# A change to a kernel

A Trainium2 kernel in Tile for eight cores. Each change is traced through the code before it is run; then its result is given, and at the end why.

## The inputs

From the reference program:

~~~python
D_MODEL = 1024
BATCH = 1
SEQ = 2048
DEPTH = 2
CHUNK = 64
HEAD_DIM = 64
ROPE_THETA = 10000.0
EPS = 1e-6
NEG_INF = -1e30
A_Q_HEADS = 8
A_KV_HEADS = 2
A_WINDOW = 128
A_WIN_CHUNKS = A_WINDOW // CHUNK
B_HEADS = 8
B_PREV_CHUNKS = 8
B_MAX_REL = 128
C_HEADS = 8
C_V_DIM = 2 * HEAD_DIM
Q_BLOCK = 128
A_Q = A_Q_HEADS * HEAD_DIM
A_KV = A_KV_HEADS * HEAD_DIM
A_W = A_Q
B_W = B_HEADS * HEAD_DIM
EVEN_IN = A_Q + 2 * A_KV + A_W + 4 * B_W
EVEN_MIX = A_W + B_W
C_QK = C_HEADS * 2 * HEAD_DIM
C_W = C_HEADS * C_V_DIM
ODD_IN = 2 * C_QK + 2 * C_W
N_EVEN = (DEPTH + 1) // 2
N_ODD = DEPTH // 2
EVEN_SIZES = (A_Q, A_KV, A_KV, A_W, B_W, B_W, B_W, B_W)
kernel_name = "chunk_causal_hybrid_swa_relbias_diffattn"
_drawn_inputs = setup_float32
def setup_float32(seed: int = 0) -> dict:
    key = jax.random.key(0)
    ks = jax.random.split(key, 24)
    f32 = jnp.float32
    def gain(k, shape):
        return jnp.ones(shape, f32) + 0.02 * jax.random.normal(k, shape, f32)
    return {
        "x": jax.random.normal(ks[0], (BATCH, SEQ, D_MODEL), f32),
        "ev_norm": gain(ks[1], (N_EVEN, D_MODEL)),
        "ev_w_in": jax.random.normal(ks[2], (N_EVEN, D_MODEL, EVEN_IN), f32) * D_MODEL ** -0.5,
        "ev_w_out": jax.random.normal(ks[3], (N_EVEN, EVEN_MIX, D_MODEL), f32) * EVEN_MIX ** -0.5,
        "ev_a_q_norm": gain(ks[4], (N_EVEN, HEAD_DIM)),
        "ev_a_k_norm": gain(ks[5], (N_EVEN, HEAD_DIM)),
        "ev_a_sinks": jax.random.normal(ks[6], (N_EVEN, A_Q_HEADS), f32),
        "ev_b_q_norm": gain(ks[7], (N_EVEN, HEAD_DIM)),
        "ev_b_k_norm": gain(ks[8], (N_EVEN, HEAD_DIM)),
        "ev_b_rel_bias": 0.5 * jax.random.normal(ks[9], (N_EVEN, B_HEADS, 2 * B_MAX_REL + 1), f32),
        "od_norm": gain(ks[10], (N_ODD, D_MODEL)),
        "od_w_in": jax.random.normal(ks[11], (N_ODD, D_MODEL, ODD_IN), f32) * D_MODEL ** -0.5,
        "od_w_out": jax.random.normal(ks[12], (N_ODD, C_W, D_MODEL), f32) * C_W ** -0.5,
        "od_q_norm": gain(ks[13], (N_ODD, HEAD_DIM)),
        "od_k_norm": gain(ks[14], (N_ODD, HEAD_DIM)),
        "od_lambda_q1": 0.1 * jax.random.normal(ks[15], (N_ODD, HEAD_DIM), f32),
        "od_lambda_k1": 0.1 * jax.random.normal(ks[16], (N_ODD, HEAD_DIM), f32),
        "od_lambda_q2": 0.1 * jax.random.normal(ks[17], (N_ODD, HEAD_DIM), f32),
        "od_lambda_k2": 0.1 * jax.random.normal(ks[18], (N_ODD, HEAD_DIM), f32),
        "od_subln": gain(ks[19], (N_ODD, C_V_DIM)),
    }
def setup_float32(seed=0):
    import zlib
    import numpy as np
    out = dict(_drawn_inputs(seed))
    spreads = {}
    factors = {'ev_norm': 8.0,
     'ev_a_q_norm': 8.0,
     'ev_a_k_norm': 8.0,
     'ev_a_sinks': 8.0,
     'ev_b_q_norm': 8.0,
     'ev_b_k_norm': 8.0,
     'ev_b_rel_bias': 2.875,
     'od_norm': 3.695,
     'od_q_norm': 7.012,
     'od_k_norm': 7.223,
     'od_lambda_q1': 2.692,
     'od_lambda_k1': 3.707,
     'od_lambda_q2': 2.876,
     'od_lambda_k2': 5.849,
     'od_subln': 8.0}
    for name, (base, spread) in spreads.items():
        noise = np.random.default_rng([zlib.crc32(name.encode()), seed]).standard_normal(out[name].shape)
        drawn = base * np.exp(spread * noise) if base else spread * noise
        out[name] = __import__('jax').numpy.asarray(drawn.astype(out[name].dtype))
    for name, factor in factors.items():
        out[name] = (out[name] * factor).astype(out[name].dtype)
    return out
def setup_inputs():
    return {k: jnp.asarray(v).astype(jnp.bfloat16) for k, v in setup_float32(0).items()}
~~~

## The kernel

This version passes the check below.

~~~python
import math
import numpy as np
import concourse.bass as bass
import concourse.tile as tile
from concourse import mybir
from concourse.masks import make_identity
F32 = mybir.dt.float32
F16 = mybir.dt.float16
BF16 = mybir.dt.bfloat16
ACT = mybir.ActivationFunctionType
ALU = mybir.AluOpType
AX = mybir.AxisListType
S, D, P, NT = 2048, 1024, 128, 16
EPS = 1e-6
BIG = 60000.0
GROUPS = [list(range(8))]
EVEN_OFF = dict(aq=0, ak=512, av=640, ag=768, bq=1280, bk=1792, bv=2304, bg=2816)
def input_shard_spec():
    eight = ("core_a", "core_b", "hbm")
    return {
        "ev_a_sinks": (None, eight),
        "ev_b_rel_bias": (None, eight, None),
    }
def _tables():
    inv = 1.0 / (10000.0 ** (np.arange(0, 64, 2, dtype=np.float32) / np.float32(64)))
    ang = np.arange(S, dtype=np.float32)[:, None] * inv[None, :].astype(np.float32)
    cos, sin = np.cos(ang).astype(np.float32), np.sin(ang).astype(np.float32)
    tok = lambda a: np.ascontiguousarray(a.reshape(NT, P, 32).transpose(1, 0, 2))
    ch = np.arange(S) // 64
    oh16 = (ch[None, :] % 16 == np.arange(16)[:, None]).astype(np.float32)
    oh32 = (ch[None, :] == np.arange(32)[:, None]).astype(np.float32)
    qa = np.zeros((16, S), np.float32)
    qb = np.zeros((32, S), np.float32)
    for t in range(NT):
        for cq in (2 * t, 2 * t + 1):
            cols = slice(cq * 64, cq * 64 + 64)
            okA = {(cq - j) % 16 for j in range(3)}
            okB = {(cq - j) % 16 for j in range(9)}
            for j in range(16):
                qa[j, cols] = 0.0 if j in okA else -BIG
                qb[j, cols] = 0.0 if j in okB else -BIG
            for c in range(2 * t - 8, 2 * t - 2):
                qb[16 + c % 16, cols] = 1.0
    qc = np.where(np.arange(32)[:, None] <= ch[None, :], 0.0, -BIG).astype(np.float32)
    auxA = np.stack([qa, oh16 * BIG], 1)
    auxB = np.stack([qb, np.concatenate([oh16 * BIG, oh16], 0)], 1)
    auxC = np.zeros((64, 2, S), np.float32)
    auxC[0, 1] = 1.0
    auxC[1:33] = np.stack([qc, oh32 * BIG], 1)
    return tok(cos), tok(sin), auxA.astype(np.float16), auxB.astype(np.float16), auxC.astype(np.float16)
def kernel(tc, ins, outs):
    nc = tc.nc
    out = outs[0]
    cos_np, sin_np, auxA_np, auxB_np, auxC_np = _tables()
    cos_d = nc.inline_tensor(cos_np, name="cos_tab")
    sin_d = nc.inline_tensor(sin_np, name="sin_tab")
    auxA_d = nc.inline_tensor(auxA_np, name="aux_a")
    auxB_d = nc.inline_tensor(auxB_np, name="aux_b")
    auxC_d = nc.inline_tensor(auxC_np, name="aux_c")
    lam_init = 0.8 - 0.6 * math.exp(-0.3)
    V, A, G, PE = nc.vector, nc.scalar, nc.gpsimd, nc.tensor
    pid = nc.partition_id()
    from contextlib import ExitStack
    with ExitStack() as es:
        es.enter_context(nc.allow_non_contiguous_dma(reason="small gathers"))
        es.enter_context(nc.allow_low_precision(reason="fp16 operands"))
        cst = es.enter_context(tc.tile_pool(name="cst", bufs=1))
        wk = es.enter_context(tc.tile_pool(name="wk", bufs=3))
        sm = es.enter_context(tc.tile_pool(name="sm", bufs=6))
        l1s = ExitStack()
        l1p = l1s.enter_context(tc.tile_pool(name="l1p", bufs=1))
        es.enter_context(tc.manual_schedule(engines={mybir.EngineType.PE, mybir.EngineType.Activation, mybir.EngineType.DVE, mybir.EngineType.Pool}))
        xo = cst.tile([P, 2, D], BF16, name="xo")
        nc.sync.dma_start(out=xo[:, 0, :], in_=ins["x"][0, bass.ds(pid * 128, 128), :])
        g1 = cst.tile([P, D], BF16, name="g1", tag="gd")
        A.dma_start(out=g1[:], in_=ins["ev_norm"][0].partition_broadcast(P))
        nc.sync.dma_start(out=xo[:, 1, :], in_=ins["x"][0, bass.ds(pid * 128 + 1024, 128), :])
        mhalf = cst.tile([P, 4], F32, name="mhalf")
        V.memset(mhalf[:], -0.5)
        warm = cst.tile([P, 1], F32, name="warm")
        A.activation(warm[:], mhalf[:, 0:1], ACT.Exp)
        QKa = l1p.tile([P, 2, S], F16, name="QKa")
        QKb = l1p.tile([P, 2, S], F16, name="QKb")
        V.memset(QKa[64:128], 0.0)
        V.memset(QKb[0:64], 0.0)
        rt2 = []
        def bload(ap1d, n, name):
            t = cst.tile([P, n], BF16, name=name)
            nc.sync.dma_start(out=t[:], in_=ap1d.partition_broadcast(P))
            return t
        gaq = bload(ins["ev_a_q_norm"][0], 64, "gaq")
        gak = bload(ins["ev_a_k_norm"][0], 64, "gak")
        gbq = bload(ins["ev_b_q_norm"][0], 64, "gbq")
        gbk = bload(ins["ev_b_k_norm"][0], 64, "gbk")
        gq2 = bload(ins["od_q_norm"][0], 64, "gq2")
        gk2 = bload(ins["od_k_norm"][0], 64, "gk2")
        cosT = cst.tile([P, NT, 32], F32, name="cosT", tag="yr0")
        sinT = cst.tile([P, NT, 32], F32, name="sinT", tag="yr1")
        nc.sync.dma_start(out=cosT[:], in_=cos_d[:])
        nc.sync.dma_start(out=sinT[:], in_=sin_d[:])
        w1 = cst.tile([P, 8, 512], BF16, name="w1")
        w1v = ins["ev_w_in"][0].rearrange("(k p) n -> p k n", p=P)
        kvh = (pid // 4) * 64
        hq = pid * 64
        secs = [("aq", hq), ("bq", hq), ("ak", kvh), ("bk", hq), ("av", kvh), ("bv", hq), ("ag", hq), ("bg", hq)]
        for j, (nm, off) in enumerate(secs):
            nc.sync.dma_start(out=w1[:, :, j * 64:(j + 1) * 64], in_=w1v[:, :, bass.ds(off + EVEN_OFF[nm], 64)])
        idb = cst.tile([P, P], BF16, name="idb")
        make_identity(nc, idb[:])
        idh = cst.tile([P, P], F16, name="idh")
        V.tensor_copy(idh[:], idb[:])
        QK2 = cst.tile([P, 2, 2, S], F16, name="QK2")
        hT = [cst.tile([P, 1024], F16, name=f"hT{h}") for h in range(2)]
        yT = [cst.tile([P, 8, 128], F16, name=f"yT{h}") for h in range(2)]
        x2 = cst.tile([P, 2, D], F32, name="x2")
        def rms_scale(dst, ssq, inv_n, eps, n):
            t = sm.tile([P, n], F32, name="rms_t", tag=f"rms{n}")
            V.tensor_scalar(t[:], ssq, inv_n, eps, ALU.mult, ALU.add)
            G.tensor_tensor(dst, t[:], mhalf[:, 0:n], ALU.pow)
        def a2a(src, dst):
            with tc.collective(replica_groups=GROUPS, shared_outs=[dst[:]], sems=1) as cc:
                (recv,) = cc.sems
                inc = cc.remote_dma_broadcast_einops(dst[:], src[:], remote_sem=recv, rearrange="R p S c -> S p R c")
                cc.wait_inc(recv, inc, acquire=[dst[:]])
        def gather(src, dst):
            with tc.collective(replica_groups=GROUPS, shared_outs=[dst[:]], sems=1) as cc:
                (recv,) = cc.sems
                inc = cc.remote_dma_broadcast_einops(dst[:], src[:], remote_sem=recv, repeat="R p f -> S p R f")
                cc.wait_inc(recv, inc, acquire=[dst[:]])
        pst = ExitStack()
        ps_ = pst.enter_context(tc.tile_pool(name="ps1", bufs=1, space=bass.MemoryType.PSUM))
        class PS:
            def tile(self, shape, dt, name=None, tag=None):
                tag = tag or name
                return ps_.tile(shape, dt, name=name, tag=tag, bufs={"pj": 2, "S": 2}.get(tag, 1))
        ps = PS()
        hn = {}
        nsq = {}
        def power(h, n):
            if n == 0:
                nsq[h] = (wk.tile([P, D], F16, name="h16", bufs=1), sm.tile([P, 2], F32, name="ss4"))
            h16, ss = nsq[h]
            c = slice(n * 512, (n + 1) * 512)
            A.activation(h16[:, c], x2[:, h, c], ACT.Square, accum_out=ss[:, n:n + 1])
        def norm_a(h):
            h16, ss = nsq[h]
            st_ = sm.tile([P, 1], F32, name="ss2")
            V.tensor_tensor(st_[:], ss[:, 0:1], ss[:, 1:2], ALU.add)
            rs = sm.tile([P, 1], F32, name="rs2")
            rms_scale(rs[:], st_[:], 1.0 / D, EPS, 1)
            hn[h] = (h16, rs)
        def norm_b(src, gain, h):
            h16, rs = hn[h]
            for n in range(2):
                c = slice(n * 512, (n + 1) * 512)
                V.scalar_tensor_tensor(h16[:, c], src[:, c], rs[:], gain[:, c], ALU.mult, ALU.mult)
            hn[h] = h16
        def spread(h, dst, tag="pt", copy=A.copy):
            h16 = hn[h]
            th = ps.tile([P, 8, P], F16, name="thp", tag=tag)
            for k in range(8):
                PE.transpose(th[:, k, :], h16[:, k * P:(k + 1) * P], idh[:])
            for n in range(2):
                copy(hT[h][:, n * 512:(n + 1) * 512], th[:, 4 * n:4 * n + 4].rearrange("p k c -> p (k c)"))
            gather(hT[h], dst)
        hA1 = [cst.tile([P, 8, 1024], F16, name=f"hB{h}", tag=f"xh{h}") for h in range(2)]
        rs0 = []
        for h in range(2):
            ss = sm.tile([P, 1], F32, name="ss2")
            A.activation(hT[h][:], xo[:, h, :], ACT.Square, accum_out=ss[:])
            rs0.append(sm.tile([P, 1], F32, name="rs2"))
            rms_scale(rs0[h][:], ss[:], 1.0 / D, EPS, 1)
        for h in range(2):
            h16 = wk.tile([P, D], F16, name="h16", bufs=1)
            th = ps.tile([P, 8, P], F16, name="thp", tag=("pt", "x")[h])
            for n in range(2):
                c = slice(n * 512, (n + 1) * 512)
                V.scalar_tensor_tensor(h16[:, c], xo[:, h, c], rs0[h][:], g1[:, c], ALU.mult, ALU.mult)
                for k in range(4 * n, 4 * n + 4):
                    PE.transpose(th[:, k, :], h16[:, k * P:(k + 1) * P], idh[:])
                A.copy(hT[h][:, c], th[:, 4 * n:4 * n + 4].rearrange("p k c -> p (k c)"))
            gather(hT[h], hA1[h])
            if h == 0:
                V.memset(QKa[64:65, 0, 0:1], 0.0)
                V.memset(QKb[0:1, 0, 0:1], 0.0)
        nc.sync.dma_start(out=QKa[64:80], in_=auxA_d[:])
        nc.sync.dma_start(out=QKb[0:32], in_=auxB_d[:])
        rel = ins["ev_b_rel_bias"]
        T = nc.dram_tensor("rel_ext", [1, 384], BF16)
        r1 = rel[0, 0:1, :]
        nc.sync.dma_start(out=T[0:1, 0:256], in_=r1[:, 1:257])
        nc.sync.dma_start(out=T[0, 256:383].unsqueeze(1), in_=r1[0, 256:257].partition_broadcast(127))
        biasn = l1p.tile([P, 256], BF16, name="biasn")
        hk = l1p.tile([P, 256], BF16, name="hk")
        cfb = cst.tile([P, 1], BF16, name="cfb")
        V.memset(cfb[:], 1.0)
        nc.sync.dma_start(out=cfb[16:32], in_=r1[0, 256:257].partition_broadcast(16))
        sinkb = cst.tile([P, 1], BF16, name="sinkb")
        nc.sync.dma_start(out=sinkb[:], in_=ins["ev_a_sinks"][0].partition_broadcast(P))
        nc.sync.dma_start(out=hk[:], in_=bass.AP(T[:].tensor, 0, [[1, P], [1, 256]]))
        def rope_tables(gq, gk, nm, pool):
            g = cst.tile([P, 2, 64], F32, name="gt" + nm)
            gn = cst.tile([P, 2, 64], F32, name="gn" + nm)
            V.tensor_scalar(g[:, 0, :], gq[:], 0.125, None, ALU.mult)
            V.tensor_copy(g[:, 1, :], gk[:])
            V.tensor_scalar(gn[:, :, 0:32], g[:, :, 32:64], -1.0, None, ALU.mult)
            V.tensor_copy(gn[:, :, 32:64], g[:, :, 0:32])
            c = pool.tile([P, NT, 2, 64], F32, name="C" + nm)
            s = pool.tile([P, NT, 2, 64], F32, name="Sn" + nm)
            def piece(j, n):
                tab, gg, dst = ((cosT, g, c), (sinT, gn, s))[n]
                V.tensor_tensor(
                    dst[:, :, j, :].rearrange("p t (h d) -> p t h d", h=2),
                    tab[:].unsqueeze(2).to_broadcast([P, NT, 2, 32]),
                    gg[:, j, :].rearrange("p (h d) -> p h d", h=2).unsqueeze(1).to_broadcast([P, NT, 2, 32]),
                    ALU.mult)
            return c, s, [lambda j=j, n=n: piece(j, n) for j in range(2) for n in range(2)]
        C1, S1, pieces = rope_tables(gaq, gak, "1", l1p)
        rt2.extend(rope_tables(gq2, gk2, "2", cst))
        for f in pieces + rt2[2]:
            f()
        gb = cst.tile([P, 2, 64], F32, name="gb")
        V.tensor_scalar(gb[:, 0, :], gbq[:], 0.125, None, ALU.mult)
        V.tensor_copy(gb[:, 1, :], gbk[:])
        sink = cst.tile([P, 1], F32, name="sink")
        nsk = cst.tile([P, 2], F32, name="nsk")
        def biases():
            V.tensor_scalar(QKb[0:32, 0, :], QKb[0:32, 0, :], cfb[0:32], None, ALU.mult)
            V.tensor_copy(biasn[:], hk[:, ::-1])
            V.tensor_copy(sink[:], sinkb[:])
            V.memset(nsk[:], 3.0e38)
            V.tensor_scalar(nsk[:, 0:1], sinkb[:], -1.0, None, ALU.mult)
        w2 = cst.tile([P, 8, 512], BF16, name="w2")
        wo1 = cst.tile([P, 8, D], BF16, name="wo1", tag="wo")
        g2 = cst.tile([P, D], BF16, name="g2", tag="gd")
        sub = cst.tile([P, 1], BF16, name="sub")
        subs = cst.tile([P, 1], F32, name="subs")
        nlam = cst.tile([P, 1], F32, name="nlam")
        lqs = [cst.tile([P, 64], BF16, name="l" + n) for n in ("q1", "k1", "q2", "k2")]
        def late_loads():
            for t, n in zip(lqs, ("q1", "k1", "q2", "k2")):
                nc.sync.dma_start(out=t[:], in_=ins["od_lambda_" + n][0].partition_broadcast(P))
            nc.sync.dma_start(out=sub[:], in_=ins["od_subln"][0].rearrange("(p o) -> p o", o=1))
            V.memset(wo1[:, 0, 0:1], 0.0)
            for h in range(2):
                nc.sync.dma_start(out=wo1[h * 64:h * 64 + 64],
                                  in_=ins["ev_w_out"][0, h * 512:h * 512 + 512, :].rearrange("(r p) n -> p r n", p=64))
            nc.sync.dma_start(out=g2[:], in_=ins["od_norm"][0].partition_broadcast(P))
            w2v = ins["od_w_in"][0].rearrange("(k p) n -> p k n", p=P)
            for j in range(4):
                nc.sync.dma_start(out=w2[:, :, j * 128:(j + 1) * 128], in_=w2v[:, :, bass.ds(pid * 128 + j * 1024, 128)])
            for m in range(2):
                nc.sync.dma_start(out=QK2[64 - 64 * m:128 - 64 * m, m], in_=auxC_d[:])
        lsum = cst.tile([P, 2], F32, name="lsum")
        lexp = cst.tile([P, 2], F32, name="lexp")
        ltmp = cst.tile([P, 2, 64], F32, name="ltmp")
        def lambdas(n):
            if n == 0:
                G.tensor_scalar(subs[:], sub[:], 0.5 * (1.0 - lam_init), None, ALU.mult)
                for j in range(2):
                    G.tensor_tensor(ltmp[:, j], lqs[2 * j][:], lqs[2 * j + 1][:], ALU.mult)
            elif n == 1:
                for j in range(2):
                    A.activation(ltmp[:, j], ltmp[:, j], ACT.Copy, accum_out=lsum[:, j:j + 1])
                A.activation(lexp[:], lsum[:], ACT.Exp)
            else:
                G.tensor_tensor(nlam[:], lexp[:, 1:2], lexp[:, 0:1], ALU.subtract)
                G.tensor_scalar(nlam[:], nlam[:], -lam_init, None, ALU.add)
        yr = []
        V1 = l1p.tile([P, NT, 128], F16, name="V1")
        V2 = cst.tile([P, NT, 130], F16, name="V2")
        V.memset(V2[:, :, 128:130], 1.0)
        SG = cst.tile([P, NT, 128], F16, name="SG")
        hA = [cst.tile([P, 8, 1024], F16, name=f"hA{h}", tag=f"xh{h}") for h in range(2)]
        def qk_norm(pj, eps):
            sq = wk.tile([P, 256], F32, name="sq", bufs=2)
            A.activation(sq[:], pj[:, 0:256], ACT.Square)
            ss = sm.tile([P, 4], F32, name="ss")
            V.tensor_reduce(ss[:], sq[:].rearrange("p (g d) -> p g d", g=4), AX.X, ALU.add)
            rs = sm.tile([P, 4], F32, name="rs")
            rms_scale(rs[:], ss[:], 1.0 / 64, eps, 4)
            qn = wk.tile([P, 4, 64], F32, name="qn", bufs=2)
            V.tensor_tensor(qn[:], pj[:, 0:256].rearrange("p (g d) -> p g d", g=4),
                            rs[:].unsqueeze(2).to_broadcast([P, 4, 64]), ALU.mult)
            return qn
        def put_qk(ps, qk16, dlo, dhi, t):
            tq = ps.tile([P, 2, P], F16, name="tq", tag="x")
            for j in range(2):
                PE.transpose(tq[:, j, :], qk16[:, j * 128:(j + 1) * 128], idh[:])
            c = slice(t * P, (t + 1) * P)
            V.tensor_copy(dlo[0:64, :, c], tq[0:64])
            A.copy(dhi[64:128, :, c], tq[64:128])
        st = {}
        dr = {}
        def live(t):
            return 0 <= t < NT
        def project1(t, ks):
            if not live(t):
                return
            if ks[0] == 0:
                st[t] = dict(pj=ps.tile([P, 512], F32, name="pj"))
            pj = st[t]["pj"]
            for k in ks:
                PE.matmul(pj[:], hA1[t // 8][:, t % 8, k * P:(k + 1) * P], w1[:, k, :], start=(k == 0), stop=(k == 7))
        def squares1(t):
            if not live(t):
                return
            d = st[t]
            d["sq"] = wk.tile([P, 256], F32, name="sq", bufs=2)
            A.activation(d["sq"][:], d["pj"][:, 0:256], ACT.Square)
        def gates1(t):
            if not live(t):
                return
            d = st[t]
            A.activation(V1[:, t, :], d["pj"][:, 256:384], ACT.Copy, scale=0.5)
            d["th"] = wk.tile([P, 128], F32, name="th", bufs=2)
            A.activation(d["th"][:], d["pj"][:, 384:512], ACT.Tanh, scale=0.5)
            ss = sm.tile([P, 4], F32, name="ss")
            V.tensor_reduce(ss[:], d["sq"][:].rearrange("p (g d) -> p g d", g=4), AX.X, ALU.add)
            d["rs"] = sm.tile([P, 4], F32, name="rs")
            rms_scale(d["rs"][:], ss[:], 1.0 / 64, EPS, 4)
        def swish1(t):
            if not live(t):
                return
            d = st[t]
            d["sg"] = wk.tile([P, 128], F32, name="sg", bufs=6)
            V.scalar_tensor_tensor(d["sg"][:], d["th"][:], 1.0, d["pj"][:, 384:512], ALU.add, ALU.mult)
        def rotate1(t):
            if not live(t):
                return
            d = st[t]
            qn = wk.tile([P, 4, 64], F32, name="qn", bufs=2)
            V.tensor_tensor(qn[:], d["pj"][:, 0:256].rearrange("p (g d) -> p g d", g=4),
                            d["rs"][:].unsqueeze(2).to_broadcast([P, 4, 64]), ALU.mult)
            qk16 = wk.tile([P, 2, 2, 64], F16, name="qk16")
            q4 = qn[:].rearrange("p (a b) d -> p a b d", a=2)
            G.tensor_tensor(qk16[:, :, 1, :], q4[:, :, 1, :], gb[:], ALU.mult)
            t1 = wk.tile([P, 2, 64], F32, name="t1", bufs=2)
            t2 = wk.tile([P, 2, 64], F32, name="t2", bufs=2)
            G.tensor_tensor(t1[:], q4[:, :, 0, :], C1[:, t], ALU.mult)
            for h in range(2):
                G.tensor_tensor(t2[:, :, h * 32:h * 32 + 32], q4[:, :, 0, 32 - h * 32:64 - h * 32],
                                S1[:, t, :, h * 32:h * 32 + 32], ALU.mult)
            G.tensor_tensor(qk16[:, :, 0, :], t1[:], t2[:], ALU.add)
            d["qk"] = qk16
        def turn1(t):
            if live(t):
                put_qk(ps, st[t]["qk"][:].rearrange("p a b d -> p (a b d)"), QKa, QKb, t)
        def geom1(t):
            n0 = max(0, t - 1)
            nn = (t + 1 - n0) * P
            f0 = max(0, t - 4)
            nf = max(0, (t - 1 - f0)) * P
            return n0, nn, f0, nf, 256 - nn, 512 - nn, 512 + nf
        def score1(t):
            if not live(t):
                return
            n0, nn, f0, nf, a0, b0, b1 = geom1(t)
            Sx = ps.tile([P, 1024], F32, name="Sx", tag="S")
            q = slice(t * P, (t + 1) * P)
            PE.matmul(Sx[:, a0:256], QKa[:, 0, q], QKa[:, 1, n0 * P:(t + 1) * P], start=True, stop=True)
            PE.matmul(Sx[:, b0:512], QKb[:, 0, q], QKb[:, 1, n0 * P:(t + 1) * P], start=True, stop=False)
            PE.matmul(Sx[:, b0:512], idb[:], biasn[:, 256 - nn:256], start=False, stop=True)
            if nf:
                PE.matmul(Sx[:, 512:b1], QKb[:, 0, q], QKb[:, 1, f0 * P:f0 * P + nf], start=True, stop=True)
            st[t]["S"] = Sx
        def peaks1(t):
            if not live(t):
                return
            n0, nn, f0, nf, a0, b0, b1 = geom1(t)
            Sx = st[t]["S"]
            nm = sm.tile([P, 2], F32, name="nm")
            V.tensor_reduce(nm[:, 0:1], Sx[:, a0:256], AX.X, ALU.max, negate=True)
            V.tensor_reduce(nm[:, 1:2], Sx[:, b0:b1], AX.X, ALU.max, negate=True)
            V.tensor_tensor(nm[:], nm[:], nsk[:], ALU.min)
            st[t]["nm"] = nm
        def exps1(t):
            if not live(t):
                return
            n0, nn, f0, nf, a0, b0, b1 = geom1(t)
            d = st[t]
            Sx, nm = d["S"], d["nm"]
            d["p"] = p = wk.tile([P, 1024], F16, name="p1", bufs=2)
            d["l"] = l = sm.tile([P, 2], F32, name="l")
            d["es"] = es = sm.tile([P, 1], F32, name="es")
            A.activation(p[:, a0:256], Sx[:, a0:256], ACT.Exp, bias=nm[:, 0:1], accum_out=l[:, 0:1])
            A.activation(p[:, b0:b1], Sx[:, b0:b1], ACT.Exp, bias=nm[:, 1:2], accum_out=l[:, 1:2])
            A.activation(es[:], sink[:], ACT.Exp, bias=nm[:, 0:1])
        def sums1(t):
            if not live(t):
                return
            d = st[t]
            V.tensor_tensor(d["l"][:, 0:1], d["l"][:, 0:1], d["es"][:], ALU.add)
            d["r"] = sm.tile([P, 2], F32, name="r")
            V.reciprocal(d["r"][:], d["l"][:])
        def flip1(t, tag="pt"):
            if not live(t):
                return
            n0, nn, f0, nf, a0, b0, b1 = geom1(t)
            d = st[t]
            cols = [a0 + i * P for i in range(nn // P)] + [b0 + i * P for i in range(nn // P)] + [512 + i * P for i in range(nf // P)]
            d["pt"] = ps.tile([P, 8, P], F16, name="pt", tag=tag)
            for i, c in enumerate(cols):
                PE.transpose(d["pt"][:, i, :], d["p"][:, c:c + P], idh[:])
        def land1(t):
            if not live(t) or "pts" in st[t]:
                return
            n0, nn, f0, nf, a0, b0, b1 = geom1(t)
            n = 2 * (nn // P) + nf // P
            d = st[t]
            d["pts"] = wk.tile([P, 8, P], F16, name="pts", bufs=2)
            A.copy(d["pts"][:, 0:n, :], d["pt"][:, 0:n, :])
        def mix1(t, tag="x"):
            if not live(t):
                return
            n0, nn, f0, nf, a0, b0, b1 = geom1(t)
            d = st[t]
            kts = [n0 + i for i in range(nn // P)] * 2 + [f0 + i for i in range(nf // P)]
            na, n = nn // P, len(kts)
            o = ps.tile([P, 128], F32, name="o", tag=tag)
            for i in range(n):
                lo = 0 if i < na else 64
                PE.matmul(o[:, lo:lo + 64], d["pts"][:, i, :], V1[:, kts[i], lo:lo + 64],
                          start=(i == 0 or i == na), stop=(i == na - 1 or i == n - 1))
            d["y"] = y = wk.tile([P, 128], F16, name="y1")
            for j in range(2):
                c = slice(j * 64, j * 64 + 64)
                V.scalar_tensor_tensor(y[:, c], o[:, c], d["r"][:, j:j + 1], d["sg"][:, c], ALU.mult, ALU.mult)
        def tail1(t):
            if not live(t):
                return
            y = st.pop(t)["y"]
            ty = ps.tile([P, P], F16, name="ty", tag="x")
            PE.transpose(ty[:], y[:], idh[:])
            dr[t] = ty
        def drop1(t):
            if live(t):
                (A.copy if t < 11 else V.tensor_copy)(yT[t // 8][:, t % 8, :], dr.pop(t)[:])
        pos = {}
        def out1(h, n, tag):
            pos[h, n] = po = ps.tile([P, 512], F32, name="po", tag=tag)
            c = slice(n * 512, (n + 1) * 512)
            for k in range(8):
                PE.matmul(po[:], yr[h][:, k, :], wo1[:, k, c], start=(k == 0), stop=(k == 7))
        def add1(h, n):
            c = slice(n * 512, (n + 1) * 512)
            V.tensor_tensor(x2[:, h, c], pos.pop((h, n))[:], xo[:, h, c], ALU.add)
        EARLY = 2
        def project2(t, ks):
            if not live(t):
                return
            if ks[0] == 0:
                if t < EARLY:
                    st[t] = dict(pj=ps.tile([P, 1024], F32, name="Sx", tag="S"))
                else:
                    st[t] = dict(pj=ps.tile([P, 512], F32, name="pj", tag=("pj", "pj", "pt")[(t - EARLY) % 3] if t < 8 else "S"))
            pj = st[t]["pj"]
            for k in ks:
                PE.matmul(pj[:, 0:512], hA[t // 8][:, t % 8, k * P:(k + 1) * P], w2[:, k, :], start=(k == 0), stop=(k == 7))
        def gates2(t):
            if not live(t):
                return
            d = st[t]
            sq = wk.tile([P, 256], F32, name="sq", bufs=2)
            A.activation(sq[:], d["pj"][:, 0:256], ACT.Square)
            A.copy(V2[:, t, 0:128], d["pj"][:, 256:384])
            th = wk.tile([P, 128], F32, name="th", bufs=2)
            A.activation(th[:], d["pj"][:, 384:512], ACT.Tanh, scale=0.5)
            ss = sm.tile([P, 4], F32, name="ss")
            V.tensor_reduce(ss[:], sq[:].rearrange("p (g d) -> p g d", g=4), AX.X, ALU.add)
            d["rs"] = sm.tile([P, 4], F32, name="rs")
            rms_scale(d["rs"][:], ss[:], 1.0 / 64, EPS, 4)
            V.scalar_tensor_tensor(SG[:, t, :], th[:], 1.0, d["pj"][:, 384:512], ALU.add, ALU.mult)
        def rotate2(t):
            if t not in st or "qk" in st[t]:
                return
            C2, S2, _ = rt2
            d = st[t]
            qn = wk.tile([P, 4, 64], F32, name="qn", bufs=2)
            V.tensor_tensor(qn[:], d["pj"][:, 0:256].rearrange("p (g d) -> p g d", g=4),
                            d["rs"][:].unsqueeze(2).to_broadcast([P, 4, 64]), ALU.mult)
            q4 = qn[:].rearrange("p (a b) d -> p a b d", a=2)
            t1 = wk.tile([P, 2, 2, 64], F16, name="u1", bufs=3)
            t2 = wk.tile([P, 2, 2, 64], F16, name="u2", bufs=3)
            bc = lambda a, n: a.unsqueeze(2).to_broadcast([P, 2, 2, n])
            for hh, E in ((0, G), (1, V)):
                E.tensor_tensor(t2[:, :, :, hh * 32:hh * 32 + 32], q4[:, :, :, 32 - hh * 32:64 - hh * 32],
                                bc(S2[:, t, :, hh * 32:hh * 32 + 32], 32), ALU.mult)
            V.tensor_tensor(t1[:], q4, bc(C2[:, t], 64), ALU.mult)
            d["qk"] = (t1, t2)
        def turn2(t):
            if t not in st or "qk" not in st[t]:
                return
            qk16 = st.pop(t)["qk"]
            turned.add(t)
            tq = ps.tile([P, 2, P], F32, name="tq", tag="x" if t < 5 else "pj")
            for j in range(2):
                for n in range(2):
                    PE.matmul(tq[:, j, :], qk16[n][:, j].rearrange("p b d -> p (b d)"), idh[:], start=(n == 0), stop=(n == 1))
            c = slice(t * P, (t + 1) * P)
            for m in range(2):
                A.copy(QK2[m * 64:m * 64 + 64, m, :, c], tq[m * 64:m * 64 + 64])
        def regain(h, n, tag):
            out1(h, n, tag)
            add1(h, n)
        def step1(s):
            drop1(s - 6)
            land1(s - 5)
            gates1(s - 1)
            project1(s, (0, 1, 2))
            if s == 13:
                yr.extend(cst.tile([P, 8, 128], F16, name=f"yr{h}", tag=f"yr{h}") for h in range(2))
                a2a(yT[0], yr[0])
            sums1(s - 5)
            turn1(s - 2)
            swish1(s - 1)
            exps1(s - 4)
            project1(s, (3, 4))
            score1(s - 3)
            rotate1(s - 1)
            mix1(s - 5)
            peaks1(s - 3)
            if s == 14:
                for n in range(2):
                    regain(0, n, ("S", "x")[n])
                    power(0, n)
                norm_a(0)
            if s == 15:
                norm_b(x2[:, 0, :], g2, 0)
            project1(s, (5, 6, 7))
            squares1(s)
            flip1(s - 4)
            tail1(s - 5)
            if s == 1:
                biases()
                late_loads()
            if 4 <= s <= 6:
                lambdas(s - 4)
        def flush1(s):
            if s == NT:
                drop1(s - 6)
            if s > NT + 1:
                land1(s - 5)
            exps1(s - 4)
            if s == NT:
                gates1(s - 1)
                turn1(s - 2)
                score1(s - 3)
                land1(s - 5)
                peaks1(s - 3)
                swish1(s - 1)
                sums1(s - 5)
                spread(0, hA[0], "x", V.tensor_copy)
                rotate1(s - 1)
                flip1(s - 4)
                mix1(s - 5, "pj")
                score1(s - 2)
                peaks1(s - 2)
                return
            if s == NT + 1:
                land1(s - 5)
            if s == NT + 2:
                turn1(s - 3)
                score1(s - 3)
                peaks1(s - 3)
            flip1(s - 4, ("pt", "pj")[s % 2])
            sums1(s - 5)
            tail1(s - 6)
            drop1(s - 6)
            mix1(s - 5, "pj")
        turned = set()
        def step2(s_, between=None):
            project2(s_, (0, 1, 2, 3, 4, 5, 6))
            turn2(s_ - (3 if s_ < 8 else 2))
            project2(s_, (7,))
            gates2(s_)
            if s_ < 8:
                rotate2(s_ - 1)
            if between:
                between()
            if s_ >= 8:
                rotate2(s_)
        for s_ in range(NT):
            step1(s_)
        for s_ in range(NT, NT + 4):
            flush1(s_)
        land1(NT - 1)
        tail1(NT - 2)
        sums1(NT - 1)
        drop1(NT - 2)
        mix1(NT - 1, "pj")
        project2(0, (0, 1))
        tail1(NT - 1)
        drop1(NT - 1)
        a2a(yT[1], yr[1])
        project2(0, (2, 3, 4, 5, 6, 7))
        gates2(0)
        project2(1, tuple(range(8)))
        gates2(1)
        for s_ in range(EARLY):
            rotate2(s_)
        pst.close()
        l1s.close()
        ps2_ = es.enter_context(tc.tile_pool(name="ps2", bufs=1, space=bass.MemoryType.PSUM, reuse_waits="tile"))
        class PS2:
            def tile(self, shape, dt, name=None, tag=None):
                tag = tag or name
                return ps2_.tile(shape, dt, name=name, tag=tag, bufs={"S": 4, "pj": 2}.get(tag, 1))
        ps = PS2()
        for s_ in range(EARLY, 3):
            step2(s_)
        for n in range(2):
            regain(1, n, "S")
            power(1, n)
        norm_a(1)
        wo2 = cst.tile([P, 8, D], BF16, name="wo2", tag="wo")
        nc.sync.dma_start(out=wo2[:], in_=ins["od_w_out"][0].rearrange("(r p) n -> p r n", p=P))
        l2p = es.enter_context(tc.tile_pool(name="l2p", bufs=1, reuse_waits="tile"))
        wc = es.enter_context(tc.tile_pool(name="wc", bufs=2, reuse_waits="tile"))
        yT2 = [l2p.tile([P, 8, 128], F16, name=f"zT{h}") for h in range(2)]
        yr2 = [l2p.tile([P, 8, 128], F16, name=f"zr{h}") for h in range(2)]
        fin = [l2p.tile([P, D], BF16, name=f"fin{h}") for h in range(2)]
        s2 = {}
        def unit_list(i):
            return [(i, k0, min(i + 1, k0 + 4)) for k0 in range(0, i + 1, 4)]
        def score2(i, k0):
            d = s2.setdefault(i, {})
            k1 = min(i + 1, k0 + 4)
            w, wo = (k1 - k0) * P, (min(k1, i) - k0) * P
            n = i // 4 + 1
            q = slice(i * P, (i + 1) * P)
            if k0 == 0:
                d["nm16"] = sm.tile([P, 2], F16, name="nm16")
                if n > 1:
                    d["nm"] = sm.tile([P, 2, 4], F32, name="nm2")
            Sx = [ps.tile([P, 512], F32, name="Sa", tag="S") for m in range(2)]
            if wo:
                for m in range(2):
                    r = slice(m * 64, m * 64 + 64)
                    PE.matmul(Sx[m][:, 0:wo], QK2[r, m, 0, q], QK2[r, m, 1, k0 * P:k0 * P + wo], start=True, stop=True)
            if w > wo:
                for m in range(2):
                    PE.matmul(Sx[m][:, wo:w], QK2[:, m, 0, q], QK2[:, m, 1, q], start=True, stop=True)
            for m in range(2):
                dst = d["nm"][:, m, k0 // 4:k0 // 4 + 1] if n > 1 else d["nm16"][:, m:m + 1]
                V.tensor_reduce(dst, Sx[m][:, 0:w], AX.X, ALU.max, negate=True)
            if k1 == i + 1 and n > 1:
                V.tensor_reduce(d["nm16"][:], d["nm"][:, :, 0:n], AX.X, ALU.min)
        def seat2(i):
            d = s2[i]
            row = ps.tile([P, 2, P], F32, name="row", tag="S")
            for m in range(2):
                PE.matmul(row[0:1, m, :], d["nm16"][:, m:m + 1], idh[:], start=True, stop=True)
            for m in range(2):
                r = 64 - 64 * m
                A.copy(QK2[r:r + 1, m, 0, i * P:(i + 1) * P], row[0:1, m])
            d["seated"] = True
        def flip2(u, m):
            i, k0, k1 = u
            q = slice(i * P, (i + 1) * P)
            St = ps.tile([P, 4, P], F32, name="St", tag="pj")
            for k in range(k0, k1):
                PE.matmul(St[:, k - k0, :], QK2[:, m, 1, k * P:(k + 1) * P], QK2[:, m, 0, q], start=True, stop=True)
            pm = wc.tile([P, 4, P], F16, name="pm", bufs=6)
            A.activation(pm[:, 0:k1 - k0], St[:, 0:k1 - k0], ACT.Exp)
            return pm
        def mix2(u, m, pm):
            i, k0, k1 = u
            d = s2[i]
            if "o" not in d:
                d["o"] = ps.tile([P, 260], F32, name="o", tag=("x", "pt")[rank[i] % 2])
            for k in range(k0, k1):
                PE.matmul(d["o"][:, m * 130:m * 130 + 129], pm[:, k - k0, :], V2[:, k, 0:129],
                          start=(k == 0 and m == 0), stop=(k == i and m == 1))
        def blend2(i):
            d = s2[i]
            o = d["o"]
            w = sm.tile([P, 4], F32, name="w2s")
            A.activation(w[:, 0:1], o[:, 128:129], ACT.Copy, scale=nlam[:])
            A.copy(w[:, 1:2], o[:, 258:259])
            A.activation(w[:, 2:3], o[:, 128:129], ACT.Copy, scale=math.sqrt(EPS))
            t2 = wc.tile([P, 128], F32, name="t2b", bufs=2)
            A.activation(t2[:], o[:, 130:258], ACT.Copy, scale=w[:, 0:1])
            A.activation(w[:, 3:4], w[:, 2:3], ACT.Square, scale=w[:, 1:2])
            d["w"], d["t2"] = w, t2
        def join2(i):
            d = s2[i]
            d["oc"] = oc = wc.tile([P, 128], F32, name="oc", bufs=3)
            V.scalar_tensor_tensor(oc[:], d["o"][:, 0:128], d["w"][:, 1:2], d["t2"][:], ALU.mult, ALU.add)
            d["ep"] = d["w"][:, 3:4]
        def scale2(i):
            d = s2[i]
            jk = wc.tile([P, 128], F32, name="jk", bufs=1)
            ss = sm.tile([P, 1], F32, name="sso")
            A.activation(jk[:], d["oc"][:], ACT.Square, accum_out=ss[:])
            d["og"] = og = wc.tile([P, 128], F32, name="og", bufs=2)
            E = V if i == order[-1] else G
            E.tensor_tensor(og[:], d["oc"][:], SG[:, i, :], ALU.mult)
            t = sm.tile([P, 1], F32, name="rst")
            E.tensor_scalar(t[:], ss[:], 1.0 / 128, d["ep"], ALU.mult, ALU.add)
            rs = sm.tile([P, 1], F32, name="rso")
            G.tensor_tensor(rs[:], t[:], mhalf[:, 0:1], ALU.pow)
            d["f"] = rs
        def shape2(i):
            d = s2[i]
            d["y"] = y = wc.tile([P, 128], F16, name="y2", bufs=6)
            (V if i == order[-1] else G).tensor_scalar(y[:], d["og"][:], d["f"][:], None, ALU.mult)
        def keep_warm(n):
            junk = ps.tile([P, 512], F32, name="junk", tag="S")
            for _ in range(n):
                PE.matmul(junk[:], idh[:], QK2[:, 0, 1, 0:512], start=True, stop=True)
        def tail2(grp):
            if grp == clans[-1]:
                keep_warm(10)
            ty = ps.tile([P, 4, P], F16, name="ty2", tag="pj")
            for n, i in enumerate(grp):
                PE.transpose(ty[:, n, :], s2.pop(i)["y"][:], idh[:])
            s2["ty", grp] = ty
        def drop2(grp):
            i = grp[0]
            A.activation(yT2[i // 8][:, i % 8:i % 8 + len(grp), :], s2.pop(("ty", grp))[:, 0:len(grp)], ACT.Copy, scale=subs[:])
        fa = [cst.tile([P, 2, 8, 512], BF16, name=f"fa{h}", tag=f"xh{h}") for h in range(2)]
        po2 = {}
        def out2(h, n, ks):
            c = slice(n * 512, (n + 1) * 512)
            if ks[0] == 0:
                po2[h, n] = ps.tile([P, 512], F32, name="po2", tag="S")
            po = po2[h, n]
            for k in ks:
                PE.matmul(po[:], yr2[h][:, k, :], wo2[:, k, c], start=(k == 0), stop=(k == 7))
            if ks[-1] == 7:
                V.tensor_tensor(fin[h][:, c], po[:], x2[:, h, c], ALU.add)
        def deliver(h, n):
            c = slice(n * 512, (n + 1) * 512)
            gather(fin[h][:, c], fa[h][:, n])
            store(h, n)
        def store(h, n):
            c = slice(n * 512, (n + 1) * 512)
            ov = out[0, h * 1024:(h + 1) * 1024, c].rearrange("(r p) d -> p r d", p=P)
            nc.sync.dma_start(out=ov, in_=fa[h][:, n])
        order = list(range(NT))
        rank = {i: n for n, i in enumerate(order)}
        clans = [(0, 1, 2, 3), (4, 5, 6, 7), (8, 9, 10, 11), (12, 13, 14), (15,)]
        units = [u for i in order for u in unit_list(i)]
        NU = len(units)
        AHEAD = 6
        plan = {}
        def at_tick(j, kind, f, *a):
            plan.setdefault((j, kind), []).append((f, a))
        def fire(j, kind):
            for f, a in plan.pop((j, kind), []):
                f(*a)
        LO, HI = (0, 1, 2, 3), (4, 5, 6, 7)
        def arrive(j, grp):
            drop2(grp)
            if 7 in grp:
                a2a(yT2[0], yr2[0])
                for n in range(2):
                    at_tick(j + 4 + 3 * n, "pe", out2, 0, n, LO)
                    at_tick(j + 5 + 3 * n, "pe", out2, 0, n, HI)
                    at_tick(j + 6 + 3 * n, "pe", deliver, 0, n)
            if grp == clans[-1]:
                a2a(yT2[1], yr2[1])
                keep_warm(9)
                with tc.collective(replica_groups=GROUPS, shared_outs=[fa[1][:]], sems=2) as cc:
                    incs = []
                    for n in range(2):
                        out2(1, n, LO + HI)
                        incs.append(cc.remote_dma_broadcast_einops(fa[1][:, n], fin[1][:, n * 512:(n + 1) * 512],
                                                                   remote_sem=cc.sems[n], repeat="R p f -> S p R f"))
                    for n in range(2):
                        cc.wait_inc(cc.sems[n], incs[n], acquire=[fa[1][:, n]])
                for n in range(2):
                    store(1, n)
        todo, wait = [], []
        for n, (i, k0, k1) in enumerate(units):
            todo.append((score2, i, k0))
            todo.extend((seat2, t) for t in wait)
            wait = [i] if k1 == i + 1 else []
        todo.extend((seat2, t) for t in wait)
        asked = 0
        def ask(n):
            nonlocal asked
            while todo:
                f, *a = todo[0]
                if n == 0 or (f is score2 and a[0] not in turned):
                    return
                if f is score2:
                    n -= 1
                    asked += 1
                todo.pop(0)
                f(*a)
        step2(3, lambda: ask(1))
        norm_b(x2[:, 1, :], g2, 1)
        step2(4, lambda: ask(1))
        spread(1, hA[1], "S")
        for s_ in range(5, 8):
            step2(s_, lambda: ask(1))
        START = 3
        j, held, t, nxt = 0, None, 0, 8
        while j < NU or held or plan:
            now, u = [], None
            fire(t, "join")
            if j < NU and s2.get(units[j][0], {}).get("seated"):
                u = units[j]
                j += 1
            for m in range(2):
                if u:
                    now.append(flip2(u, m))
                if held:
                    mix2(held[0], m, held[1][m])
            fire(t, "pe")
            fire(t, "act")
            if START <= t and nxt < NT:
                step2(nxt, lambda: ask(1))
                nxt += 1
            else:
                if t < 3:
                    rotate2(7)
                    turn2(5 + t)
                if nxt in (NT, NT + 1):
                    turn2(nxt - 2)
                    nxt += 1
                ask(2 if asked - j < 8 else 1)
            fire(t, "dve")
            if held and held[0][2] == held[0][0] + 1:
                i = held[0][0]
                at_tick(t + 1, "join", blend2, i)
                at_tick(t + 1, "join", join2, i)
                at_tick(t + 2, "act", scale2, i)
                at_tick(t + 2, "dve", shape2, i)
                for grp in clans:
                    if i == max(grp, key=lambda t: rank[t]):
                        at_tick(t + 4, "pe", tail2, grp)
                        at_tick(t + 4, "act", arrive, t + 4, grp)
            held = (u, now) if u else None
            t += 1
~~~

## The check

Each version is built for the chip and then run in the instruction-level simulator with its race detector on. The run must end, and the outputs must be finite and agree with the reference within bounds. A version can fail by a data race, a semaphore race, a deadlock, NaN or inf, wrong values, a read of memory that it has not written, or a refusal by the build. The simulator fills memory that was never written with NaN and refuses most reads of bytes that still belong to an earlier tile. Tile gives a tile its slot at its first write; tiles of one tag take their slots in the order in which the code first writes them, while other ready work may be reordered; a deadlock over slots is found when the kernel is built.

## Change 1, to the kernel above

~~~diff
--- before.py
+++ after.py
@@ -4,6 +4,7 @@
 import concourse.tile as tile
 from concourse import mybir
 from concourse.masks import make_identity
+from concourse.libnrt import PhysicalAddress, get_dma_mask_from_physical, logical_to_physical_core_id
 F32 = mybir.dt.float32
 F16 = mybir.dt.float16
 BF16 = mybir.dt.bfloat16
@@ -763,15 +764,20 @@
                 a2a(yT2[1], yr2[1])
                 keep_warm(9)
                 with tc.collective(replica_groups=GROUPS, shared_outs=[fa[1][:]], sems=2) as cc:
-                    incs = []
                     for n in range(2):
                         out2(1, n, LO + HI)
-                        incs.append(cc.remote_dma_broadcast_einops(fa[1][:, n], fin[1][:, n * 512:(n + 1) * 512],
-                                                                   remote_sem=cc.sems[n], repeat="R p f -> S p R f"))
-                    for n in range(2):
-                        cc.wait_inc(cc.sems[n], incs[n], acquire=[fa[1][:, n]])
-                for n in range(2):
-                    store(1, n)
+                    for arm in tc.SwitchCoreId([mybir.EngineType.Pool, mybir.EngineType.SP]):
+                        first, me = arm.logical - arm.logical % 8, arm.logical % 8
+                        chip = [logical_to_physical_core_id(first + r, arm.node_id_4, trn_type="TRN2") for r in range(8)]
+                        masks = [get_dma_mask_from_physical(c, chip[0]) for c in chip]
+                        root = PhysicalAddress.from_phys(chip[0], node_id=arm.node_id_4)
+                        for n in range(2):
+                            cc.remote_dma(fa[1][:, n, me], fin[1][:, n * 512:(n + 1) * 512], remote_sem=cc.sems[n],
+                                          pid=root.pnc, routing_id=root.rid, dma_engine_mask=masks[me])
+                        if me == 0:
+                            for n in range(2):
+                                cc.wait_inc(cc.sems[n], sum(bin(m).count("1") for m in masks), acquire=[fa[1][:, n]])
+                                store(1, n)
         todo, wait = [], []
         for n, (i, k0, k1) in enumerate(units):
             todo.append((score2, i, k0))
~~~

### Trace

1. Hunks in order.
 - Import: `PhysicalAddress, get_dma_mask_from_physical, logical_to_physical_core_id`. No buffer is touched.
 - `arrive`, last clan: `incs`, the two `remote_dma_broadcast_einops` calls, the unconditional `wait_inc` loop and the unconditional `store(1, n)` loop go.
 - In their place stands `for arm in tc.SwitchCoreId([Pool, SP])`. Every arm makes two `cc.remote_dma` calls into `fa[1][:, n, me]` with `cc.sems[n]`. Only the arm with `me == 0` contains `wait_inc` and `store`.
 - Touched: `fa[1]` (tag `xh1`), `fin[1]`, two collective semaphores, DRAM `out`. No pool, tag or PSUM tile is new.

2. Names. `fa[1]`, `fin[1]`, `cc` and `out2` existed in the old block. `mybir.EngineType.Pool` is already used in `manual_schedule`. `bin(m)` needs integer masks; the bodies of the imported functions are not printed. The Trainium skill does not say what they return.

3. Shapes. `fa[1]` is `[P, 2, 8, 512]`, so `fa[1][:, n, me]` is `[128, 512]` BF16. `fin[1][:, n*512:(n+1)*512]` is `[128, 512]` BF16. With `me = 0`, `n = 0` the destination row holds elements 0..511. With `me = 3`, `n = 1` it holds 4096 + 1536 = 5632..6143. With `me = 7`, `n = 1` it holds 7680..8191, the last of 8192. The eight senders write disjoint slices, and the two `n` values do too. The old einops form `R p f -> S p R f` put sender R at the same index, so the layout agrees.

4. Who writes `fin[1]` before it is sent? `out2(1, n, LO + HI)` has `ks[0] == 0` and `ks[-1] == 7`, so it allocates the PSUM tile, runs eight matmuls and ends with `V.tensor_tensor(fin[h][:, c], po[:], x2[:, h, c], ALU.add)`. Both trips precede the switch. The send reads through the tile, so Tile orders it after the DVE write. The loss is only overlap: the first half is now sent after the second `out2` is issued. This question closes on the `fin[h][:, c]` write.

5. Is the destination free on the root? `fa[1]` shares `xh1` with `hA[1]`, which `project2` reads for tiles 8 to 15. `shared_outs=[fa[1][:]]` still names the whole tile, so the collective still declares the buffer that peers write. How the ready signals are produced for a plain `remote_dma` is not in the printed lines. The declaration itself is unchanged.

6. Semaphore count on the root. Each sender `r` uses `masks[r]`, built from `get_dma_mask_from_physical(chip[r], chip[0])`. The root waits for `sum(bin(m).count("1") for m in masks)`. If each engine in a mask posts one increment, the total for `sems[0]` is the sum over eight senders, its own send included, and `sems[1]` gets the same. Could the wait pass before one sender has landed? The threshold is the full sum, so a missing sender leaves the value below it. The skill's DMA page warns that only the full count means that data has landed, and the full count is what is awaited. Whether `remote_dma` posts exactly the popcount is a library matter not printed.

7. Two halves on two semaphores: `sems[0]` gates `fa[1][:, 0]` and `sems[1]` gates `fa[1][:, 1]`. A later half cannot fill the earlier half's count. Each `store(1, n)` follows its own `acquire=[fa[1][:, n]]`. On the root, every byte stored has therefore been received, provided the increments are as in step 6.

8. Engines in the arm. `store` issues `nc.sync.dma_start`, so SP takes part, and SP is in the list beside Pool. The engine that carries `remote_dma` and `wait_inc` is not shown. Nothing else is traced inside the arms, so no compute engine is asked to branch.

9. Can a core wait for ever? Cores 1 to 7 have no `wait_inc` and send twice each. The root waits for eight sends per half, and the arms of all eight cores contain the sends ahead of any wait, the root's own included. No cycle shows. The old form made every core wait on eight peers, and that wait is gone from seven cores together with its stores.

10. What do cores 1 to 7 now write to `out`? Take core 5, `me = 5`. `deliver(0, n)` still runs on it: `gather(fin[0]...)` fills its `fa[0]`, and `store(0, n)` writes `out[0, 0:1024, c]` for both column halves. For `h = 1` the rows are 1024..2047. The only lines that store them are `store(1, n)` under `if me == 0`, and core 5 takes the other side. No other line in the kernel writes `out`. Its rows 1024 to 2047 stay unwritten: 1024 × 1024 BF16 values.

11. Is `out` one tensor for the whole group, so that the root's store covers them? `input_shard_spec` names only `ev_a_sinks` and `ev_b_rel_bias`; nothing shards or shares an output. In the version before, all eight cores store both halves in full, with no core-dependent index in `ov`. Were `out` one shared buffer, there would be eight unordered writers to the same bytes. So `out` reads as one copy per core, and the broadcast with a store on every core is what filled seven of them. Which copies the check compares is not printed.

12. What would the missing half hold? The simulator fills never-written memory with NaN, so a comparison of any of those seven copies finds NaN in rows 1024..2047 rather than finite wrong numbers. The copy on core 0 is complete by steps 6 and 7.

13. Weighing. The transport to core 0 closes on shape, index and count. The fault that stands is certain on every schedule for cores 1 to 7: half of `out` is never stored, because `store(1, n)` moved under `if me == 0`. It matters unless only the root's copy is compared, and that remains the chief way to pass. Possible builder objections to `remote_dma` inside arms rank below, being unseen. The forecast is NaN in the outputs of the other seven cores.

Verdict before the run: it produces NaN or inf (chance of passing: 40 in 100).

### Result

The version passed the check.

## Why change 1 passed

A near version read memory that it had not written, or went out of bounds:

~~~text
concourse.bass_interp.WorkerFailure: Worker process crashed during simulation: 2 (exit code 1), 3 (exit code 1), 5 (exit code 1), 6 (exit code 1), 8 (exit code 1)
Worker 2 raised RuntimeError: Attempt to read data for sbuf tensor fa1_1734 (id: 385) accessed memory that's potentially conflicting with
- hA1_281 (line 275, id: 71)
(The other workers' errors are in this exception's `raised`, and on stderr.)
~~~

From that version to this one:

~~~diff
--- before.py
+++ after.py
@@ -767,5 +767,5 @@
                     for n in range(2):
                         out2(1, n, LO + HI)
-                    for arm in tc.SwitchCoreId([mybir.EngineType.Pool]):
+                    for arm in tc.SwitchCoreId([mybir.EngineType.Pool, mybir.EngineType.SP]):
                         first, me = arm.logical - arm.logical % 8, arm.logical % 8
                         chip = [logical_to_physical_core_id(first + r, arm.node_id_4, trn_type="TRN2") for r in range(8)]
@@ -778,6 +778,5 @@
                             for n in range(2):
                                 cc.wait_inc(cc.sems[n], sum(bin(m).count("1") for m in masks), acquire=[fa[1][:, n]])
-                for n in range(2):
-                    store(1, n)
+                                store(1, n)
         todo, wait = [], []
         for n, (i, k0, k1) in enumerate(units):
~~~

The place most likely to break is `store(1, n)` on the seven cores that receive nothing. Every arm sends to `root`, so only the core with `me == 0` gets data in its `fa[1]`. That tile takes tag `xh1` after `hA[1]`.

In the near version the `store(1, n)` loop stood after the switch, so every core read its own `fa[1]`. On a non-root core no transfer had filled it, and its bytes still belonged to `hA[1]`. The message names that pair: reading `fa1_1734` conflicts with `hA1_281`. It is worker 2's error. Workers 3, 5, 6 and 8 also crashed, but their errors are not shown, and the mapping from workers to cores is not printed.

Here the store sits under `if me == 0:`, behind `wait_inc(..., acquire=[fa[1][:, n]])`. The wait declares a count rather than holding an engine. The later store, in the same arm, reads the acquired buffer and so waits for that arm's sum. Listing `SP` beside `Pool` likely lets the arm hold the `nc.sync` store.

The deciding rule, drawn from the message, is that the simulator refuses most reads of a tile whose bytes still belong to an earlier one, this store's among them; here only a core that has received `fa[1]` may store it. Rows 1024 to 2047 are now stored by the root alone. The pass shows the check did not need them from the other cores, likely because it compares one copy or `out` is common. This settles nothing about a chip.

The trace in hindsight. The forecast went wrong in step 13, on the reading of `out` taken in step 11. Step 10 rightly found that only the root stores the `h = 1` rows. Step 12 spoke only of what "a comparison of any of those seven copies" would find. Step 13 then forecast NaN as if the check made that comparison, although step 11 had closed with "Which copies the check compares is not printed." An unknown of the checker was turned into a forecast of NaN. Unwritten DRAM rows yield NaN only where something reads them.

The printed code left the other reading open. The change narrows the sends and the store together to `chip[0]`, which is coherent if one core's result is enough.

Step 9 treated `wait_inc` as a wait that cores execute. It only declares a count and holds no engine: the root's later store of the acquired half waits for that count, and so does the end of the kernel. Step 8 was also wrong that "no compute engine is asked to branch": `Pool`, in the switch's list, is the GpSimd engine, which is a compute engine. Step 5 stopped at "The declaration itself is unchanged" and never asked who reads `fa[1]` on cores that receive nothing. That question finds the near version's fault and shows why the store had to move into the arm.

To carry over. When a broadcast is narrowed to one receiver, check that every read of the destination sits in that receiver's arm. Before calling the other cores' missing stores a fault, establish whose output is compared.
